# A change to a kernel

A Trainium2 kernel in raw Bass. Each change is traced through the code before it is run; then its result is given, and at the end why.

## The inputs

From the reference program:

~~~python
D_MODEL = 1024
BATCH = 1
SEQ = 1024
DEPTH = 1
GRID_W = 64
CTX_LEN = 256
EPS = 1e-6
HG_HEADS = 4
HG_DIM = 128
HG_WIDTH = HG_HEADS * HG_DIM
CHUNK = 32
ATT_HEADS = 8
ATT_KV_HEADS = 2
HEAD_DIM = 64
ATT_WIDTH = ATT_HEADS * HEAD_DIM
KV_WIDTH = ATT_KV_HEADS * HEAD_DIM
WINDOW = 128
BLOCK = 128
ROPE_THETA = 10000.0
D_FF = ((8 * D_MODEL + 3 * 256 - 1) // (3 * 256)) * 256
CTX_COLS = 3 * HG_WIDTH + 2 * KV_WIDTH
IN_COLS = CTX_COLS + 2 * HG_WIDTH + ATT_WIDTH + 2 * D_MODEL
_first_inputs = first_inputs
_narrow_inputs = first_inputs
N_GROUPS = 4
GROUP_W = D_MODEL // N_GROUPS
MIX_W = N_GROUPS * GROUP_W
SSD_HEAD_DIM = 64
SSD_HEADS = GROUP_W // SSD_HEAD_DIM
SSD_BC_GROUPS = 2
SSD_STATE = 128
SSD_CONV = 3
SSD_CHUNK = 128
SSD_XBC = GROUP_W + 2 * SSD_BC_GROUPS * SSD_STATE
SSD_IN = GROUP_W + SSD_XBC + 2 * SSD_HEADS
NA_HEAD_DIM = 64
NA_HEADS = GROUP_W // NA_HEAD_DIM
NA_KH = 8
NA_KW = 16
NA_QB = 16
NA_KSPAN = 32
NA_IN = 3 * GROUP_W
ML_HEAD_DIM = 64
def setup_inputs(seed=0):
    out = dict(first_inputs(seed))
    for name, value in second_inputs(seed + 1).items():
        if name != "x":
            out[name + "_2"] = value
    return out
def setup_inputs(seed=0):
    import zlib
    import numpy as np
    out = dict(_drawn_inputs(seed))
    spreads = {}
    factors = {'ctx': 3.575,
     'hgrn_lb_logits': 3.073,
     'q_norm_w': 8.0,
     'k_norm_w': 8.0,
     'attn_sinks': 5.25}
    for name, (base, spread) in spreads.items():
        noise = np.random.default_rng([zlib.crc32(name.encode()), seed]).standard_normal(out[name].shape)
        drawn = base * np.exp(spread * noise) if base else spread * noise
        out[name] = jnp.asarray(drawn.astype(out[name].dtype))
    for name, factor in factors.items():
        out[name] = (out[name] * factor).astype(out[name].dtype)
    return out
~~~

## The kernel

This version passes the check below. Parts that the changes do not touch are left out, as marked.

~~~python
import math
from contextlib import ExitStack
import numpy as np
import concourse.bass as bass
from concourse import mybir
F32 = mybir.dt.float32
F32R = mybir.dt.float32r
I32 = mybir.dt.int32
ALU = mybir.AluOpType
ACT = mybir.ActivationFunctionType
AX = mybir.AxisListType
P = 128
# ... lines 13 to 17 left out
HALF = 512
# ... lines 19 to 24 left out
for _name, _w in (
# ... lines 26 to 28 left out
    ("ib", 1), ("fb", 1), ("ml_g", 256), ("hcw", 18), ("hcb", 6), ("hb1", 1), ("hb2", 1), ("hfreq", 2),
# ... lines 30 to 101 left out
        self.big, self.at, self.end = big, at, end
# ... lines 103 to 131 left out
class Program:
# ... lines 133 to 147 left out
        self.ps = ctx.enter_context(nc.psum_tensor("banks", [P, 8, HALF], F32))
# ... lines 149 to 169 left out
        self.vch = self.sem("vector_step")
# ... lines 171 to 198 left out
        at = {n: M_F + 4096 + 2048 * i for i, n in enumerate((
            "b11_low", "b21_low", "b11_high", "b21_high", "b11", "b21", "b12", "t2", "b22", "t3", "b22_high", "b12_high", "b12_low", "b22_low"))}
        raw = {n: self.plain(f"block_{n}", at[n], 4 * HALF)(4, HALF) for n in ("b11", "b21", "b12", "b22", "t2", "t3")}
        raw["t1"], raw["t4"] = raw["b11"], raw["b21"]
        parts = {n: self.rounded(f"block_{n}", at[n], 4 * HALF)(4, HALF) for n in (
            "b11_low", "b21_low", "b11_high", "b21_high", "b22_high", "b12_high", "b12_low", "b22_low")}
# ... lines 205 to 227 left out
    def rounded(self, name, at, n=KT * T):
# ... lines 229 to 236 left out
    def col(self, name, i=0, n=1, parts=P):
        at = PP[name][0] + i
        return self.pp[0:parts, at:at + n]
    def param(self, name, parts=P):
        at, w = PP[name]
# ... lines 242 to 249 left out
        for engine in ("tensor", "scalar", "vector"):
# ... lines 251 to 279 left out
        for engine in ("sync", "tensor", "gpsimd", "vector", "scalar"):
# ... lines 281 to 319 left out
def linear_fm(pg, name, w, ktiles, act, n_tiles, spans, evac, engine, per_group=2, first=None):
# ... lines 321 to 375 left out
    pg.stage(name=name, sync=sync, tensor=tensor, **{engine: read})
# ... lines 377 to 402 left out
    pg.stage(name=name, sync=sync, tensor=tensor, **{engine: read})
# ... lines 404 to 437 left out
        self.pg, self.squares, self.rs = pg, squares, rs
# ... lines 439 to 446 left out
        self.pg.achain(e)(e.activation(v, bank, ACT.Ln, bias=self.pg.eps[:, 0:1], scale=1.0 / D))
        e.activation(v, v, ACT.Exp, scale=-0.5).then_inc(self.rt.sem, 1)
class SplitNorm:
    def __init__(self, pg, scale, shift, high, low, y, rs=None, kept=None):
        self.pg, self.scale, self.shift, self.high, self.low, self.y, self.kept = pg, scale, shift, high, low, y, kept
# ... lines 452 to 481 left out
def linear_split(pg, name, w, evac, act=None, first=None, early=None):
# ... lines 483 to 500 left out
    pg.squares = squares = Squares(pg, [(2 * (i // fills) + t, s) for i, (t, s) in enumerate(place)])
# ... lines 502 to 567 left out
        weights(0)
        if early is not None:
            weights(1)
        if act is not None:
            tiles(4, KT)
        if early is None:
            weights(1)
        for g in range(NG):
            if g + 2 < NG:
                weights(g + 2)
            for q in range(fills):
                i = fills * g + q
                if i == NG * fills - 2:
                    squares.roots.root(e, 0, sum_bank)
                if i == NG * fills - 1:
                    squares.ahead.first_rounded(e, 0, 6)
                e.wait_ge(pg.ps_free, f0 + i + 1)
                squares.square(e, i)
                if i in (NG * fills - 4, NG * fills - 3):
                    squares.ahead.first_weights_high(e, i - (NG * fills - 4))
        squares.ahead.first_rounded(e, 6, KT)
    def vector(e):
        def weights(g):
            if early is not None and not late(g):
                act_split.wait(e, KT)
            for n, c in enumerate(parts(g)):
                high.wait(e, g + 2 if g else n + 1)
                e.tensor_tensor(low_of(g)[:, g % 2, c], pg.slots[(g0 + g) % 2][:, c], SH[:, g % 2, c].bitcast(F32),
                                ALU.subtract).then_inc(split.sem, 1)
        def tiles(a, b):
            for i, k in enumerate(order[a:b], a):
                act_high.wait(e, i + 1)
                e.tensor_tensor(HL[:, k, :], act[:, k, :], HH[:, k, :].bitcast(F32), ALU.subtract).then_inc(act_split.sem, 1)
        if act is not None:
            tiles(0, 4)
        if early is not None:
            act_split.wait(e, 4)
        weights(0)
        if early is not None:
            weights(1)
        elif act is not None:
            tiles(4, KT)
        if early is None:
            weights(1)
        if first:
            first(e)
        if early is not None:
            early.add(e)
            tiles(4, KT)
        e.wait_ge(pg.ps_free, f0)
        for g in range(NG):
            for q in range(fills):
                t, s = place[fills * g + q]
                f = f0 + fills * g + q
                e.wait_ge(pg.ps_full, f + 1)
                evac(e, 2 * g + t, s, pg.ps[:, f % 8, :], (s * HALF, (s + 1) * HALF)).then_inc(pg.ps_free, 1)
                i = fills * g + q
                squares.add(e, i)
                if i in (NG * fills - 4, NG * fills - 3):
                    squares.ahead.first_weights_low(e, i - (NG * fills - 4))
                if i == NG * fills - 2:
                    squares.ahead.first_scaled(e, 0, 6)
            if g + 2 < NG:
                weights(g + 2)
        squares.ahead.first_scaled(e, 6, KT)
    squares.raw_free = lambda e: split.wait(e, NG + 1)
    pg.stage(name=name, sync=sync, tensor=tensor, scalar=scalar, vector=vector)
def filter_network(pg, xs):
    pg.rn_all = pg.perm_left(2 * 256)
    rn = pg.rn_all.rearrange("p (o x) -> p o x", o=2)
    pg.filter_sum, pg.filter_diff = (pg.scratch_dram(f"filter_{n}", P, NCH, 512) for n in ("sum", "diff"))
    win = Mem(pg.big, M_B1 + 6144, M_W1)(NCH, 256)
    m = Mem(pg.big, M_W1 + KT * TC, M_ROOTS)
    feats, e1, e2, e3 = (m(T) for _ in range(4))
    w1, w2, w3 = m(64), m(64), m(1024)
    HT, scr = m(2, 1024), m(2, 1024)
    SUM, DIFF = (v.rearrange("p (a b) -> p a b", a=2) for v in (e2, e3))
    tables, windows = pg.sem("filter_tables_loaded"), pg.sem("filter_window_loaded")
    a_rd, r_rd, s_rd, f_rd, f_cp = (pg.sem(f"hy_{n}") for n in ("layer", "angle", "sine", "filter", "filter_windowed"))
    sq_rd, ss_rd, rt_rd = (pg.shared_sem(f"norm_{n}", c) for n, c in (("squares", NCH), ("sums", NCH), ("roots", 1)))
# ... lines 648 to 654 stand in the diff
        e.dma_start(win, pg.d["hy_window"]).then_inc(windows, 16)
    def sync_store(e):
        for c in range(NCH):
            e.wait_ge(d_rd, c + 1)
            e.dma_start(pg.filter_sum[:, c, :], SUM[:, c % 2, :]).then_inc(stored[c % 2], 16)
            e.dma_start(pg.filter_diff[:, c, :], DIFF[:, c % 2, :]).then_inc(stored[c % 2], 16)
# ... lines 661 to 674 stand in the diff
            if c < NCH:
                if c >= 2:
                    e.wait_ge(f_cp, c - 1)
                for s in range(2):
                    mm = e.matmul(pg.ps[:, filter_bank(c) + s, :], e1[r64, c * P:(c + 1) * P], w3[r64, s * HALF:(s + 1) * HALF],
                                  start=True, stop=True)
                mm.then_inc(f_rd, 1)
            if c:
                sq_rd.wait(e, c)
                for o in range(2):
                    for d in range(2):
                        mm = e.matmul(pg.ps[:, 6 + o, 0:256], pg.ones, scr[:, (c - 1) % 2, 512 * o + 256 * d:512 * o + 256 * d + 256],
                                      start=(c == 1 and d == 0), stop=(c == NCH and d == 1))
                mm.then_inc(ss_rd.sem, 1)
            if c % 2:
# ... lines 690 to 697 stand in the diff
            if c >= 2:
                ss_rd.wait(e, c - 1)
            e.activation(scr[:, c % 2, :], HT[:, c % 2, :], ACT.Square).then_inc(sq_rd.sem, 1)
            yield 3
        xs.roots(e)
        ss_rd.wait(e, NCH)
        e.activation(rn, pg.ps[:, 6:8, 0:256], ACT.Sqrt, bias=pg.eps[:, 0:1]).then_inc(rt_rd.sem, 1)
# ... lines 705 to 719 stand in the diff
                e.wait_ge(f_rd, c + 1)
                if c >= 2:
                    e.wait_ge(d_rd, c - 1)
                for s in range(2):
                    ins = e.tensor_tensor(HT[:, c % 2, s * HALF:(s + 1) * HALF].rearrange("p (d x) -> p d x", d=2),
                                          pg.ps[:, filter_bank(c) + s, :].rearrange("p (d x) -> p d x", d=2),
                                          win[:, c:c + 1, :].to_broadcast([P, 2, 256]), ALU.mult)
                ins.then_inc(f_cp, 1)
            if c:
                n = c - 1
                sq_rd.wait(e, n + 1)
                if n >= 2:
                    e.wait_ge(stored[n % 2], 32 * (n // 2))
                v = HT[:, n % 2, :].rearrange("p (o d x) -> p o d x", o=2, d=2)
                if n == 0:
                    ch(e.memset(v[0:1, :, 1, :], 0.0))
                ch(e.tensor_tensor(wide(SUM[:, n % 2, :]), v[:, :, 0, :], v[:, :, 1, :], ALU.add))
                e.tensor_tensor(wide(DIFF[:, n % 2, :]), v[:, :, 0, :], v[:, :, 1, :], ALU.subtract).then_inc(d_rd, 1)
            if c % 2:
                yield 1
    def vector_after(e):
        rt_rd.wait(e, 1)
        pg.vchain(e)(e.reciprocal(rn, rn))
    pg.filter_after = vector_after
    def vector_stored(e):
        for n in range(2):
            e.wait_ge(stored[n], 16 * NCH)
    return {"stored": vector_stored, "sync_load": sync_load, "sync_store": sync_store, "tensor": tensor, "scalar": scalar, "vector": vector}
class InputSquares:
    def __init__(self, pg):
        self.pg = pg
        x, ctx = pg.x, pg.ctx_raw
        self.tiles = [(s, k, x[:, k, s * HALF:(s + 1) * HALF]) for s in range(2) for k in range(KT)] + [(2, k, ctx[:, k, :]) for k in range(KT)]
        m = Mem(pg.big, M_ROOTS, M_END - 4 * D)
        rs, buf = m(TA), m(HALF)
        self.rs = [rs[:, 0:HALF], rs[:, HALF:T], rs[:, T:TA]]
        self.sums = [pg.spare[:, 0, 0:HALF], pg.spare[:, 0, HALF:T], pg.spare[:, 1, 0:TC]]
        self.buf = [buf, pg.spare[:, 1, TC:TC + HALF]]
        self.squared, self.added = pg.sem("input_squares"), pg.shared_sem("norm_added", 3 * (KT - 1)).sem
        self.summed, self.logs = pg.sem("input_sums"), pg.shared_sem("norm_logs", 3).sem
    def adds_below(self, i):
        return i - -(-i // KT)
    def scalar(self, e):
        e.wait_ge(self.pg.x_loaded, 32)
        for i, (s, k, v) in enumerate(self.tiles):
            a = self.adds_below(i)
            if k and a >= 2:
                e.wait_ge(self.added, a - 1)
            dst = self.buf[a % 2][:, 0:v.shape[-1]] if k else self.sums[s]
            e.activation(dst, v, ACT.Square).then_inc(self.squared, 1)
            yield
    def pool(self, e):
        for i, (s, k, v) in enumerate(self.tiles):
            a = self.adds_below(i)
            if k:
                e.wait_ge(self.squared, i + 1)
                if a:
                    e.wait_ge(self.added, a)
                e.tensor_tensor(self.sums[s], self.sums[s], self.buf[a % 2][:, 0:v.shape[-1]], ALU.add).then_inc(self.added, 1)
    def tensor(self, e):
        e.wait_ge(self.added, 3 * (KT - 1))
        e.wait_ge(self.squared, 3 * KT)
        for s in range(2):
            e.matmul(self.pg.ps[:, 4 + s, :], self.pg.ones, self.sums[s], start=True, stop=True).then_inc(self.summed, 1)
        e.wait_ge(self.logs, 1)
        e.matmul(self.pg.ps[:, 4, 0:TC], self.pg.ones, self.sums[2], start=True, stop=True).then_inc(self.summed, 1)
    def roots(self, e):
        for s in range(3):
            e.wait_ge(self.summed, s + 1)
            w = self.rs[s].shape[-1]
            e.activation(self.rs[s], self.pg.ps[:, 4 + s % 2, 0:w], ACT.Ln, bias=self.pg.eps[:, 0:1], scale=1.0 / D).then_inc(self.logs, 1)
        e.wait_ge(self.logs, 3)
        for s in range(3):
            e.activation(self.rs[s], self.rs[s], ACT.Exp, scale=-0.5)
def modulation_first(pg):
    ng = MOD_FIRST // 2
    f0 = pg.fill
    pg.fill += ng
    m = Mem(pg.big, M_H, M_W1)
    slots, rows = m(ng, 2 * KT * P), m(2 * ng, D)
# ... lines 800 to 828 left out
    pg.input_squares = xs = InputSquares(pg)
# ... lines 830 to 854 left out
    pg.stage(name="modulation_1", sync=in_turn(filt["sync_load"], sync, filt["sync_store"]), tensor=weave(filt["tensor"], tensor),
             gpsimd=xs.pool, scalar=in_turn(lb_exps, weave(filt["scalar"], scalar)),
             vector=in_turn(lb_terms, weave(filt["vector"], vector), lb_bounds, filt["stored"]))
# ... lines 858 to 861 left out
        self.pg, self.gain = pg, gain
# ... lines 863 to 865 left out
        self.bank = pg.ps[:, 6, :]
# ... lines 867 to 873 left out
        pg, squares = self.pg, self.pg.squares
# ... lines 875 to 881 left out
        pg, squares = self.pg, self.pg.squares
# ... lines 883 to 889 left out
        pg = self.pg
# ... lines 891 to 894 left out
        pg.stage(name=name, sync=sync)
        return 16 * len(self.PIECES)
def setup(pg):
    pg.cond_ready = pg.sem("cond_ready")
    const = pg.sem("constants_set")
    pg.x_loaded = pg.sem("x_loaded")
    pg.ctx_raw = Mem(pg.big, M_W1, M_END)(KT, TC)
# ... lines 902 to 907 left out
        ch = pg.vchain(e)
# ... lines 909 to 917 left out
    pg.stage(name="setup", gpsimd=pool, vector=vector, scalar=scalar, tensor=tensor)
    modulation_first(pg)
def bounds(pg):
    pg.lb = pg.perm_left(8)
    pg.one_minus_lb = pg.perm_left(8)
# ... lines 923 to 931 left out
        ch = pg.vchain(e)
# ... lines 933 to 944 left out
        ch = pg.vchain(e)
# ... lines 946 to 953 left out
def modulation_rest(pg, part, at=None):
# ... lines 955 to 988 left out
def window_attention(pg):
# ... lines 990 to 997 left out
    S = mx_(4, 641)
# ... lines 999 to 1003 left out
    pg.hgrn_v, pg.v_kept = pg.scratch_dram("hgrn_values", 4, P, TA // P, P), pg.sem("hgrn_values_stored")
    yat = Mem(pg.big, M_YAT, M_YHG)(4, T)
    pg.yat = yat
# ... lines 1007 to 1048 left out
    pg.stage(name="attention_q", sync=q_sync, tensor=q_tensor)
# ... lines 1050 to 1132 left out
    def p_vector(e):
        ch = pg.vchain(e)
        modulations = mod_steps(e)
        ch(e.tensor_scalar(stat[:, 0, 0:1], pg.col("q_norm"), 0.125, None, ALU.mult))
# ... lines 1137 to 1142 left out
        def scale(t):
# ... lines 1144 to 1146 left out
            e.scalar_tensor_tensor(out=v, in0=v, scalar=stat[:, 0, 0:1] if t < 4 else pg.col("k_norm"),
# ... lines 1148 to 1160 left out
    pg.stage(name="attention_rotate", sync=v_sync, gpsimd=in_turn(pool, mod_pool), scalar=p_scalar,
             tensor=weave(p_tensor, v_tensor), vector=p_vector)
# ... lines 1163 to 1224 left out
    def vector(e):
        ch = pg.vchain(e)
        for p in range(N // 2):
            for i in (2 * p, 2 * p + 1):
# ... lines 1229 to 1237 left out
                e.tensor_scalar(nm[:, i:i + 1], mx[:, i:i + 1], pg.col("sink", h), -1.0, ALU.max,
# ... lines 1239 to 1243 left out
    pg.core_at = core_at = pg.at()
    def gpsimd(e):
# ... lines 1246 to 1248 left out
        for i in range(N):
# ... lines 1250 to 1253 left out
            e.tensor_copy(S[:, i % 4, 640:641], pg.col("sink", h)).then_inc(sinks, 1)
# ... lines 1255 to 1279 left out
    pg.stage(name="attention", tensor=tensor, vector=vector, gpsimd=gpsimd, scalar=scalar)
# ... lines 1281 to 1283 left out
        self.pg, self.f0 = pg, f0
# ... lines 1285 to 1315 left out
        at = self.slot(i)
# ... lines 1317 to 1322 left out
        self.pg, self.ring = pg, ring
# ... lines 1324 to 1329 left out
        pg, (i, s) = self.pg, divmod(p, 2)
# ... lines 1331 to 1334 left out
        bank = pg.ps[:, self.bank(p), :]
        e.matmul(bank, w_hi, pg.h1_high[k][:, a:b], start=(k == 0), stop=False)
        e.matmul(bank, w_hi, pg.h1_low[:, k, a:b], start=False, stop=False)
        mm = e.matmul(bank, w_lo, pg.h1_high[k][:, a:b], start=False, stop=(k == KT - 1))
# ... lines 1339 to 1350 left out
def hgrn(pg):
# ... lines 1352 to 1368 left out
    S = m(16, P)
# ... lines 1370 to 1380 left out
    pg.merge_ring = ring = MergeRing(pg, f0)
    pg.merge_gates = mg = MergeGates(pg, ring)
    (f_rd, l_rd, c_rd, n_rd, e_rd, q_rd, t_rd, k_cp, u_rd, s_rd, sc_rd, sm_rd, o_rd, o_cp,
# ... lines 1384 to 1390 left out
    pg.branches_dram = pg.scratch_dram("branch_inputs", KT, P, T)
    pg.branches_kept = pg.sem("branch_inputs_stored")
    pg.heads_kept = [pg.shared_sem("head_outputs_stored_0", 32), Signal(pg.loaded, 32)]
    pg.hgrn_done = done
# ... lines 1395 to 1438 left out
    def tensor(e):
# ... lines 1440 to 1494 left out
        def chunks(h):
            e.wait_ge(v_loaded[h % 2], 16 * (h // 2 + 1))
            e.wait_ge(q_rd, 2 * h + 2)
            for s in range(STEPS):
# ... lines 1499 to 1505 left out
                if 1 <= s <= 2 * NT:
# ... lines 1507 to 1511 left out
                    if E:
                        e.wait_ge(s_rd, E)
# ... lines 1514 to 1528 left out
                if s >= 2:
# ... lines 1530 to 1532 left out
                    if k >= 2:
                        L = 16 * h + u - 4
                        e.wait_ge(sm_rd, L + 1)
                        e.wait_ge(s_rd, 20 * h + u + 1)
# ... lines 1537 to 1655 left out
    def vector(e):
        ch = pg.vchain(e)
# ... lines 1658 to 1669 left out
        def gated(h):
            y_turned.wait(e, h + 1)
            for s in range(2):
                half = slice(s * HALF, (s + 1) * HALF)
                g = G[:, h % 2, half]
                ins = e.scalar_tensor_tensor(out=g, in0=pg.ps[:, s, :], scalar=pg.col("hg_norm"), in1=g,
# ... lines 1676 to 1691 left out
        for h in range(HEADS):
# ... lines 1693 to 1718 left out
            for s in range(2 * NT + 1):
                if s < 2 * NT:
# ... lines 1721 to 1726 left out
                    if E:
                        e.wait_ge(s_rd, E)
                    for n in range(4):
# ... lines 1730 to 1737 left out
                        else:
                            ins.then_inc(s_rd, 1)
# ... lines 1740 to 1764 left out
    pg.stage(name="hgrn", gpsimd=pool, sync=sync, tensor=tensor, scalar=scalar, vector=vector)
# ... lines 1766 to 1781 left out
    pg.merge_ring_0_used = lambda e: ring.used(e, ring.ALL - 3)
    pg.merge_full = lambda e: ring.used(e, ring.ALL - 1)
# ... lines 1784 to 1898 left out
    pg.stage(name="merge", gpsimd=pool, tensor=tensor, scalar=scalar, vector=vector)
# ... lines 1900 to 1923 left out
        self.pg, self.w, self.scale, self.shift, self.hidden, self.x_kept = pg, w_gu, scale, shift, hidden, x_kept
# ... lines 1925 to 2033 left out
        at = 4 * (n - DIRECT)
# ... lines 2035 to 2043 left out
        pg = self.pg
# ... lines 2045 to 2064 left out
        pg = self.pg
# ... lines 2066 to 2074 left out
        pg = self.pg
# ... lines 2076 to 2109 left out
        bank = self.bank(n, i)
# ... lines 2111 to 2173 left out
        pg = self.pg
# ... lines 2175 to 2202 left out
        at = 4 * (n // 2)
# ... lines 2204 to 2213 left out
        pg = self.pg
# ... lines 2215 to 2227 left out
        pg = self.pg
# ... lines 2229 to 2239 left out
        pg = self.pg
# ... lines 2241 to 2251 left out
        pg = self.pg
# ... lines 2253 to 2305 left out
        pg = self.pg
# ... lines 2307 to 2371 left out
def ffn(pg, name, w_gu, w_down, gate, scale, shift, mod=None, spill=None):
# ... lines 2373 to 2376 left out
    pg.squares = squares = Squares(pg, [(i % KT, i // KT) for i in range(2 * KT)])
# ... lines 2378 to 2524 left out
    pg.stage(name=name, sync=sync, gpsimd=pool, tensor=tensor, scalar=scalar, vector=vector)
# ... lines 2526 to 2532 left out
    pg.squares = squares = Squares(pg, [(t, 0) for t in range(KT)] + [(t, 1) for t in (*top_tiles, *low_tiles)])
# ... lines 2534 to 2792 left out
    pg.stage(name=name, sync=sync, gpsimd=pool, tensor=tensor, scalar=scalar, vector=vector)
    pg.together(name, 2)
def block_1(pg):
    pg.x_kept, pg.kept = pg.scratch_dram("x_kept", P, KT, T), [pg.sem(f"x_kept_{s}") for s in range(2)]
# ... lines 2797 to 2804 left out
NCH = T // C2
TWO_SPANS = [(0, HALF), (HALF, T)]
HY_F = 33
TURN_HI = 6.28125
TURN_LO = 2.0 * math.pi - TURN_HI
ROUND = 1.5 * 2.0 ** 23
# ... lines 2811 to 2844 left out
        ch(e.scalar_tensor_tensor(out=v, in0=v, scalar=0.0, in1=a3, op0=ALU.max, op1=ALU.add))
# ... lines 2846 to 2859 left out
def convolve(pg, e, ch, u, out, w, b, tile):
    n = 6
    ch(e.tensor_scalar(out, u[:, 1:T + 1], pg.col(w, n + tile), pg.col(b, tile), ALU.mult, ALU.add))
    ch(e.scalar_tensor_tensor(out=out, in0=u[:, 0:T], scalar=pg.col(w, tile), in1=out, op0=ALU.mult, op1=ALU.add))
    return e.scalar_tensor_tensor(out=out, in0=u[:, 2:T + 2], scalar=pg.col(w, 2 * n + tile), in1=out,
# ... lines 2865 to 2901 left out
class Projections:
# ... lines 2903 to 3051 left out
    def scalar(self, e, a, b):
# ... lines 3053 to 3055 left out
        for p in range(a, b):
# ... lines 3057 to 3067 left out
            if name == "rows":
                e.activation(m.DTr[:, half], bank[0:64], ACT.Identity, bias=pg.col("dt_bias", parts=64))
# ... lines 3070 to 3082 left out
            if p == 3:
                self.sp.scalar_exp(e)
                e.activation(m.small[0:64, 0:1], pg.col("a_log", parts=64), ACT.Exp).then_inc(self.decay, 1)
# ... lines 3086 to 3178 left out
def ssd(pg, m):
# ... lines 3180 to 3236 left out
    w_rd, u_rd, s_rd = (pg.shared_sem(f"chunk_{n}", len(order)) for n in ("weighted", "updates", "states"))
    def tensor(e):
        for n, (s, d, c) in enumerate(order):
            w_rd.wait(e, n + 1)
            if n >= 2:
                s_rd.wait(e, n - 1)
# ... lines 3243 to 3247 left out
    def vector(e):
# ... lines 3249 to 3251 left out
        for n in range(len(order) + 2):
# ... lines 3253 to 3257 left out
            if n >= 2:
# ... lines 3259 to 3264 left out
                e.tensor_tensor(ST[:, d, nx, :], ST[:, d, nx, :], pg.ps[:, n % 2, 0:256], ALU.add).then_inc(s_rd.sem, 1)
                s_rd.wait(e, n - 1)
# ... lines 3267 to 3363 left out
def neighbourhood(pg, proj):
# ... lines 3365 to 3498 left out
    def vector(e):
# ... lines 3500 to 3502 left out
        for t in range(2):
            ch(e.scalar_tensor_tensor(out=y[:, 2 + t, :], in0=y[:, 2 + t, :], scalar=pg.col("na_g", t), in1=rr,
                                      op0=ALU.mult, op1=ALU.mult))
    return [attention, {"name": "na_norm", "tensor": tensor, "vector": vector, "scalar": scalar}], pool
def mlstm(pg, proj):
# ... lines 3508 to 3565 left out
    def vector(e):
# ... lines 3567 to 3570 left out
        ch(e.tensor_scalar(NB, NB, pg.col("fb", parts=64), -1.0, ALU.add, ALU.mult))
        ch(e.tensor_scalar(LI, LI, pg.col("ib", parts=64), None, ALU.add))
# ... lines 3573 to 3663 left out
    w_rd, u_rd, s_rd = (pg.shared_sem(f"chunk_{n}", len(order)) for n in ("weighted", "updates", "states"))
    def tensor(e):
        for n, (s, d, c) in enumerate(order):
            w_rd.wait(e, n + 1)
            if n >= 2:
                s_rd.wait(e, n - 1)
# ... lines 3670 to 3674 left out
    def vector(e):
# ... lines 3676 to 3678 left out
        for n in range(len(order) + 2):
# ... lines 3680 to 3684 left out
            if n >= 2:
# ... lines 3686 to 3693 left out
                ins.then_inc(s_rd.sem, 1)
                s_rd.wait(e, n - 1)
# ... lines 3696 to 3812 left out
class Hyena:
# ... lines 3814 to 3913 left out
    def conv_vector(self, e):
# ... lines 3915 to 3919 left out
        for t in range(6):
            out = self.XC[:, t, :]
            e.wait_ge(self.middle_tap, t + 1)
            ch(e.scalar_tensor_tensor(out=out, in0=U[:, t, 0:T], scalar=pg.col("hcw", t), in1=out, op0=ALU.mult, op1=ALU.add))
            e.scalar_tensor_tensor(out=out, in0=U[:, t, 2:T + 2], scalar=pg.col("hcw", 12 + t), in1=out, op0=ALU.mult,
# ... lines 3925 to 3941 left out
    def conv_scalar(self, e):
        pg = self.pg
        e.wait_ge(self.u_loaded, 16)
        for t in range(6):
            e.activation(self.XC[:, t, :], self.U[:, t, 1:T + 1], ACT.Identity, bias=pg.col("hcb", t),
                         scale=pg.col("hcw", 6 + t)).then_inc(self.middle_tap, 1)
# ... lines 3948 to 4111 left out
def block_2(pg):
# ... lines 4113 to 4205 left out
    pg.last_norm = LastNorm(pg, lambda k: pg.col("final_g", k))
    pg.stored = pg.sem("output_stored")
    pg.stored_all = pg.last_norm.stage("norm_final", pg.stored)
def block_2_layout(l0, o, gu):
# ... lines 4210 to 4241 left out
    bands = (HY_F - 1) // 2
    tt = np.linspace(0.0, 1.0, T, dtype=f)
    ff = np.linspace(1e-4, bands - 1, bands, dtype=f)
    ang = (f(2.0 * math.pi) * (np.arange(T, dtype=f) / f(T))[:, None] * ff[None]).astype(f)
# ... lines 4246 to 4248 left out
    deltas = np.abs(np.linspace(math.log(1e-2) / 1.5, math.log(1e-2) / 0.3, 256, dtype=f))
    o["hy_window"] = np.exp(-tt[:, None] * deltas[None]).astype(f)[order].reshape(NCH, P, 256).transpose(1, 0, 2)
    turns = (order[:, None] * n[None, 0:T // 2]) % (2 * T) * (np.pi / T)
# ... lines 4252 to 4337 left out
def lay_out(i):
# ... lines 4339 to 4397 left out
    put("hb1", column(np.concatenate([l0["hy_b1_2"], pad])))
    put("hb2", column(np.concatenate([l0["hy_b2_2"], pad])))
    put("hfreq", column(np.stack([np.concatenate([l0["hy_freq_2"][n], pad]) for n in range(2)])))
# ... lines 4401 to 4416 left out
~~~

## The check

Each version is built for the chip and then run in the instruction-level simulator with its race detector on. The run must end, and the outputs must be finite and agree with the reference within bounds. A version can fail by a data race, a semaphore race, a deadlock, NaN or inf, wrong values, a read of memory that it has not written, or a refusal by the build. The simulator fills memory that was never written with NaN and refuses most reads of bytes that still belong to an earlier tile.

## Change 1, to the kernel above

~~~diff
--- before.py
+++ after.py
@@ -648,7 +648,7 @@
     d_rd, stored = pg.sem("hy_sum_and_difference"), [pg.sem(f"hy_filter_stored_{n}") for n in range(2)]
     r64 = slice(0, 64)
     wide = lambda v: v.rearrange("p (o x) -> p o x", o=2)
-    filter_bank = lambda c: 2 + 2 * ((c + 1) % 2)
+    filter_bank = lambda c: 2 + 2 * (c % 2)
     def sync_load(e):
         for dst, src in ((feats[0:HY_F], "hy_feats"), (w1[0:HY_F], "hy_w1"), (w2[0:64], "hy_w2"), (w3[0:64], "hy_w3")):
             e.dma_start(dst, pg.d[src]).then_inc(tables, 16)
@@ -661,14 +661,14 @@
     def tensor(e):
         e.wait_ge(tables, 64)
         for layer in range(2):
-            if layer:
-                e.wait_ge(s_rd, 1)
             for s in range(2):
-                mm = e.matmul(pg.ps[0:64, 4 + s, :], w1[0:HY_F] if layer == 0 else w2[r64],
-                              (feats[0:HY_F] if layer == 0 else e1[r64])[:, s * HALF:(s + 1) * HALF], start=True, stop=True)
-            mm.then_inc(a_rd, 1)
-        e.wait_ge(s_rd, 2)
+                if layer:
+                    e.wait_ge(s_rd, s + 1)
+                e.matmul(pg.ps[0:64, 4 + s, :], w1[0:HY_F] if layer == 0 else w2[r64],
+                         (feats[0:HY_F] if layer == 0 else e1[r64])[:, s * HALF:(s + 1) * HALF], start=True, stop=True).then_inc(a_rd, 1)
         for c in range(NCH + 1):
+            if c < 2:
+                e.wait_ge(s_rd, 3 + c)
             if c == NCH:
                 e.wait_ge(f_cp, NCH)
                 xs.tensor(e)
@@ -690,8 +690,10 @@
                 yield 1
     def scalar(e):
         for layer in range(2):
-            e.wait_ge(r_rd, layer + 1)
-            e.activation(e1[r64], e2[r64], ACT.Sin).then_inc(s_rd, 1)
+            for s in range(2):
+                at = slice(s * HALF, (s + 1) * HALF)
+                e.wait_ge(r_rd, 2 * layer + s + 1)
+                e.activation(e1[r64][:, at], e2[r64][:, at], ACT.Sin).then_inc(s_rd, 1)
         yield 1
         for c in range(NCH):
             e.wait_ge(f_cp, c + 1)
@@ -705,15 +707,17 @@
     def vector(e):
         ch = pg.vchain(e)
         for layer in range(2):
-            e.wait_ge(a_rd, layer + 1)
-            x, k = e2[r64], e3[r64]
-            ch(e.tensor_scalar(x, pg.ps[r64, 4:6, :].rearrange("p a b -> p (a b)"), pg.col("hb1" if layer == 0 else "hb2", parts=64),
-                               pg.col("hfreq", layer, parts=64), ALU.add, ALU.mult))
-            ch(e.tensor_scalar(k, x, 1.0 / (2.0 * math.pi), ROUND, ALU.mult, ALU.add))
-            ch(e.tensor_scalar(k, k, -ROUND, None, ALU.add))
-            ch(e.scalar_tensor_tensor(out=x, in0=k, scalar=-TURN_HI, in1=x, op0=ALU.mult, op1=ALU.add))
-            ch(e.scalar_tensor_tensor(out=x, in0=k, scalar=-TURN_LO, in1=x, op0=ALU.mult, op1=ALU.add))
-            e.tensor_scalar(x, x, 3.1415925, -3.1415925, ALU.min, ALU.max).then_inc(r_rd, 1)
+            for s in range(2):
+                at = slice(s * HALF, (s + 1) * HALF)
+                e.wait_ge(a_rd, 2 * layer + s + 1)
+                x, k = e2[r64][:, at], e3[r64][:, at]
+                ch(e.tensor_scalar(x, pg.ps[r64, 4 + s, :], pg.col("hb1" if layer == 0 else "hb2", parts=64),
+                                   pg.col("hfreq", layer, parts=64), ALU.add, ALU.mult))
+                ch(e.tensor_scalar(k, x, 1.0 / (2.0 * math.pi), ROUND, ALU.mult, ALU.add))
+                ch(e.tensor_scalar(k, k, -ROUND, None, ALU.add))
+                ch(e.scalar_tensor_tensor(out=x, in0=k, scalar=-TURN_HI, in1=x, op0=ALU.mult, op1=ALU.add))
+                ch(e.scalar_tensor_tensor(out=x, in0=k, scalar=-TURN_LO, in1=x, op0=ALU.mult, op1=ALU.add))
+                e.tensor_scalar(x, x, 3.1415925, -3.1415925, ALU.min, ALU.max).then_inc(r_rd, 1)
         e.wait_ge(windows, 16)
         for c in range(NCH + 1):
             if c < NCH:
~~~

### Trace

1. Hunks in order.
 - `filter_bank` changes from `2 + 2 * ((c + 1) % 2)` to `2 + 2 * (c % 2)`. Even c moves from banks 4,5 to 2,3, and odd c from 2,3 to 4,5.
 - `tensor`: each half's matmul of a layer now increments `a_rd`. Layer 1 waits `s_rd >= s + 1` per half. The wait `s_rd >= 2` before the chunk loop goes, and chunks 0 and 1 wait for 3 and 4.
 - `scalar`: `Sin` runs per 512-column half, waits `r_rd >= 2 * layer + s + 1`, and increments `s_rd` each time.
 - `vector`: the angle chain runs per half on bank `4 + s` and on half of `e2` and `e3`. It waits `a_rd >= 2 * layer + s + 1` and increments `r_rd` each time.

2. Semaphore values by hand, in the order (layer, s) = (0,0), (0,1), (1,0), (1,1).
 - Tensor raises `a_rd` to 1, 2, 3, 4. Vector waits 1, 2, 3, 4 and raises `r_rd` to 1, 2, 3, 4. Scalar waits 1, 2, 3, 4 and raises `s_rd` to 1, 2, 3, 4.
 - Tensor waits `s_rd` 1 before (1,0), 2 before (1,1), 3 before chunk 0 and 4 before chunk 1. Every wait has a matching producer.
 - Each semaphore has one incrementing engine. The Trainium skill states that matmuls complete in program order and that the ScalarE and VectorE queues are strict FIFO, so value n cannot be met by a later half's increment. All three names are local to `filter_network`, and no other printed line of it uses them.

3. Does layer 1 overwrite a PSUM bank that is still being read?
 - Bank 4 is written by (0,0) and read by `pg.ps[r64, 4 + s, :]` with s = 0. Matmul (1,0) rewrites it after `s_rd >= 1`. That value follows `r_rd` 1, which the last op of the vector chain raises after the `ch(...)` op that read bank 4.
 - Bank 5 is the same with `s_rd >= 2`.
 - While vector reads bank 4 for half 0, tensor may be writing bank 5 for half 1. These are different banks, which the PSUM rules allow. Later, matmul (1,0) in bank 4 may run beside vector reading bank 5, again on separate banks. The old joint read of `4:6` would have clashed here, but it is gone.

4. Chunk 0 now starts at `s_rd >= 3`, when vector may still be reading bank 5 for (1,1). Where does chunk 0 write?
 - `filter_bank(0) = 2`, so s = 0, 1 give banks 2 and 3. That is no clash with bank 5, and it is exactly what the swapped parity achieves.
 - Chunk 1 gives banks 4 and 5, issued after `s_rd >= 4`. By then both layer-1 angle chains have raised `r_rd` to 4, so both banks have been read.
 - Chunk 2 returns to 2,3 after `f_cp >= 1`, meaning chunk 0 has been windowed. Chunk 3 takes 4,5 after `f_cp >= 2`. The last chunk, 7 if NCH is 8, takes 4,5 after `f_cp >= 6`, which covers chunk 5, the previous user of 4,5.
 - The vector read and the matmul use the same lambda, so they name the same bank.

5. End of the loop: `xs.tensor` writes banks 4 and 5. The last odd chunk is now in 4,5 instead of 2,3. The branch `if c == NCH` first does `e.wait_ge(f_cp, NCH)`, which covers every chunk's window multiply. Sums use banks 6,7, which are not touched by the swap.

6. Can banks 2,3 be taken earlier than anything else in the program permits?
 - The old code put chunk 1 there, in the same run of instructions before the first `yield 1` of `tensor`, behind `s_rd >= 2` meaning all of layer 1. The new first use follows `s_rd >= 3`, meaning the first half of layer 1.
 - The engines' earlier instructions precede both. Modulation's own bank choice stands in lines left out. The printed filter code occupied 2 to 5 during the whole weave before and does so still.

7. `e1` hazards.
 - Matmul (1,0) reads `e1[:, 0:512]` after `s_rd` 1, and (1,1) reads `e1[:, 512:1024]` after `s_rd` 2, so both are written first.
 - `Sin` (1,0) overwrites columns 0 to 511 after `r_rd` 3, hence after `a_rd` 3, the completion of the matmul that read them. `Sin` (1,1) follows `a_rd` 4 the same way.
 - Chunk 0 reads columns 0 to 127 after `s_rd` 3, while `Sin` (1,1) may be writing columns 512 and up: disjoint. Chunk 1 and all later ones stand behind `s_rd` 4 on the in-order tensor queue, so chunk 4 at column 512 reads finished data.

8. `e2` and `e3` hazards, where `SUM` and `DIFF` alias them.
 - Vector (1,0) rewrites `e2[:, 0:512]` while scalar may have been reading it for (0,0). It waits `a_rd` 3, whose matmul waited `s_rd` 1, so that read is over. For (1,1), `a_rd` 4 follows `s_rd` 2.
 - The unchained last op of half 0 writes `e2` columns 0 to 511. The next op writes columns 512 and up, so the missing chain step there has nothing to order. Within a half, each read of x or k follows a `ch(...)`. The body of `vchain` is left out, but the same pattern is kept op for op.
 - `SUM[:, 0, :]` is `e2` columns 0 to 511, first written at c = 1. Before that vector waited `f_rd >= 2`, which chunk 1's matmul raised after `s_rd >= 4`. All `Sin` reads of `e2` are complete, including the second half that `SUM[:, 1, :]` reuses at c = 2.

9. Operands and values.
 - `pg.ps[r64, 4 + s, :]` is [64, 512] and x, k are [64, 512], with steps from partition 0. There is one PSUM input, the pointer scalars are [64, 1], and the output is fp32 in SBUF, which is legal for VectorE.
 - The `Sin` slices are [64, 512] on both sides. The matmul's moving operand is 512 columns, and its output is in one bank.
 - The halves cover 0 to 1024 exactly with the same bias, frequency and clamp, so the results are unchanged elementwise.

10. Deadlock: no yield is added or moved. Scalar's four `Sin` calls all precede its `yield 1`, as before. Vector's four chains precede its first yield. Tensor's (1,0) needs only (0,0) downstream work, and chunk 0 needs only (1,0). Nothing waits on something issued after itself. `windows` is waited after the layers, as before.

11. Weighing: no fault was found. The riskiest new access is chunk 0's matmul starting while vector still reads bank 5 and scalar still writes the upper half of `e1`. `filter_bank = lambda c: 2 + 2 * (c % 2)` closes the bank side, and `e.wait_ge(s_rd, 3 + c)` closes the data side and chunk 1's reuse of 4,5. What remains is the unseen bank use of neighbouring stages. The forecast is that the version passes.

Verdict before the run: it passes the check (chance of passing: 95 in 100).

### Result

The version passed the check. It also gave the right result on a Trainium2 chip.

## Why change 1 passed

A near version failed with a data race:

~~~text
PsumBankConflict: PSUM bank conflict (core 0): PE WRITE(banks) and the earlier DVE READ(banks) both use PSUM bank 5, partitions 0-31, and nothing orders them: the earlier instruction is DVE instruction #28 and engine PE is only synchronized with DVE instructions through #27.
[cut]
~~~

From that version to this one:

~~~diff
--- before.py
+++ after.py
@@ -649,5 +649,5 @@
     r64 = slice(0, 64)
     wide = lambda v: v.rearrange("p (o x) -> p o x", o=2)
-    filter_bank = lambda c: 2 + 2 * ((c + 1) % 2)
+    filter_bank = lambda c: 2 + 2 * (c % 2)
     def sync_load(e):
         for dst, src in ((feats[0:HY_F], "hy_feats"), (w1[0:HY_F], "hy_w1"), (w2[0:64], "hy_w2"), (w3[0:64], "hy_w3")):
@@ -668,6 +668,6 @@
                          (feats[0:HY_F] if layer == 0 else e1[r64])[:, s * HALF:(s + 1) * HALF], start=True, stop=True).then_inc(a_rd, 1)
         for c in range(NCH + 1):
-            if c in (0, NCH // 2):
-                e.wait_ge(s_rd, 3 + c // (NCH // 2))
+            if c < 2:
+                e.wait_ge(s_rd, 3 + c)
             if c == NCH:
                 e.wait_ge(f_cp, NCH)
~~~

The likeliest break is chunk 0's matmul starting while VectorE still reads bank 5. Its gate, `e.wait_ge(s_rd, 3 + c)` at c = 0, proves only that layer 1's first half is finished. The second half's `pg.ps[r64, 4 + s, :]` with s = 1 may still be running. `filter_bank = lambda c: 2 + 2 * (c % 2)` puts chunk 0 in banks 2 and 3. Chunk 1 takes 4 and 5, and only after `s_rd` reaches 4, which follows both layer-1 reads.

The near version lacked both parts. `(c + 1) % 2` sent chunk 0 to banks 4 and 5 behind `s_rd` 3, and the wait for 4 stood at `NCH // 2`. That fits the message: a PE write to bank 5 against a DVE read. Synchronization ended at #27, likely the last op of layer 1's first half; #28 is likely the second half's bank-5 read. By the code, swapping the banks alone would leave chunk 1 in bank 5 behind `s_rd` 3 (not run).

The deciding rule, in the message and in the Trainium skill's PSUM page, is that two engines' accesses to one bank and quadrant must be ordered.

The trace in hindsight. Steps 3 and 4 decided the case: bank 5 is still being read at `s_rd` 3, chunk 0 goes to 2 and 3, and chunk 1 waits for 4. Steps 7 and 8 close `e1`, `e2` and `e3` by the same counts: each overwrite of `e1` follows the `a_rd` of its last reader, each overwrite of `e2` follows the `s_rd` of its last `Sin`, and within the layers only VectorE touches `e3`.

Step 6 left modulation's banks open because those lines are left out. The simulator pass settles that doubt for the checker, and the correct result on the chip shows no harm in that run. Step 8 left the body of `vchain` unseen, and its use within each half is unchanged op for op.

To carry over. When a wait for a whole PSUM result is split into per-half waits, list which banks the other half still reads at each earlier start. Then check the bank that the next matmul writes and the wait before its first reuse together.
